# Moving the per-item scatter matmuls later in the expert loop, with a staged selection matrix and a warm-up Sigmoid on the Scalar engine

A Trainium2 kernel in raw Bass, reviewed for correctness before it was run.

## The reference

~~~python
import math
import jax, jax.numpy as jnp
from jax import lax
import numpy as np
D_MODEL = 1024
BATCH = 1
SEQ = 256
DEPTH = 1
N_DIFF_HEADS = 8
DIFF_HEAD_DIM = 64
DIFF_V_DIM = 2 * DIFF_HEAD_DIM
DIFF_WIDTH = N_DIFF_HEADS * DIFF_V_DIM
POOL_WINDOWS = (2, 4, 8, 16)
N_POOL_GROUPS = len(POOL_WINDOWS)
POOL_GROUP_DIM = 128
POOL_WIDTH = N_POOL_GROUPS * POOL_GROUP_DIM
N_BRANCHES = 2
IN_COLS = 3 * DIFF_WIDTH + POOL_WIDTH + N_BRANCHES * D_MODEL
ROPE_THETA = 500000.0
ROT_DIM = DIFF_HEAD_DIM // 4
Q_BLOCK = 128
N_EXPERTS = 32
TOP_K = 4
D_FF_EXPERT = D_MODEL
SWIGLU_ALPHA = 1.702
SWIGLU_LIMIT = 7.0
NORM_EPS = 1e-6
SUBLN_EPS = 1e-5
N_MOD = 6
NEG_BIG = -1e30
kernel_name = "hybrid_diffattn_pool_moe_block"
def _lambda_init(layer):
    return 0.8 - 0.6 * math.exp(-0.3 * layer)
def _rmsnorm(x, g, eps=NORM_EPS):
    xf = x.astype(jnp.float32)
    y = xf * lax.rsqrt(jnp.mean(xf * xf, axis=-1, keepdims=True) + eps)
    return (y * g.astype(jnp.float32)).astype(x.dtype)
def _partial_rope(t, positions):
    half = ROT_DIM // 2
    inv_freq = ROPE_THETA ** (-jnp.arange(half, dtype=jnp.float32) * 2.0 / ROT_DIM)
    ang = positions.astype(jnp.float32)[:, :, None] * inv_freq
    cos = jnp.cos(ang)[:, :, None, None, :]
    sin = jnp.sin(ang)[:, :, None, None, :]
    tf = t.astype(jnp.float32)
    t1, t2, rest = tf[..., :half], tf[..., half:ROT_DIM], tf[..., ROT_DIM:]
    out = jnp.concatenate([t1 * cos - t2 * sin, t2 * cos + t1 * sin, rest], axis=-1)
    return out.astype(t.dtype)
def _diff_attention(q, k, v, lam):
    B, S, H = q.shape[:3]
    nb = S // Q_BLOCK
    scale = DIFF_HEAD_DIM ** -0.5
    qt = q.transpose(3, 0, 2, 1, 4)
    kt = k.transpose(3, 0, 2, 1, 4)
    vt = v.transpose(0, 2, 1, 3)
    qb = qt.reshape(2, B, H, nb, Q_BLOCK, DIFF_HEAD_DIM).transpose(3, 0, 1, 2, 4, 5)
    kpos = jnp.arange(S)
    def block(args):
        qi, i = args
        qpos = i * Q_BLOCK + jnp.arange(Q_BLOCK)
        mask = kpos[None, :] <= qpos[:, None]
        s = jnp.einsum('cbhqd,cbhkd->cbhqk', qi, kt, preferred_element_type=jnp.float32) * scale
        s = jnp.where(mask, s, NEG_BIG)
        p = jax.nn.softmax(s, axis=-1)
        a = p[0] - lam * p[1]
        return jnp.einsum('bhqk,bhkd->bhqd', a.astype(vt.dtype), vt)
    o = lax.map(block, (qb, jnp.arange(nb)))
    return o.transpose(1, 0, 3, 2, 4).reshape(B, S, H, DIFF_V_DIM)
def _multiscale_pool(u, w_pool, pool_scale):
    B, S, _ = u.shape
    uf = u.astype(jnp.float32)
    cs = jnp.cumsum(uf, axis=1)
    t = jnp.arange(S)
    outs = []
    for g, w in enumerate(POOL_WINDOWS):
        sl = slice(g * POOL_GROUP_DIM, (g + 1) * POOL_GROUP_DIM)
        csg = cs[:, :, sl]
        lower = jnp.pad(csg[:, :S - w], ((0, 0), (w, 0), (0, 0)))
        count = jnp.minimum(t + 1, w).astype(jnp.float32)[None, :, None]
        outs.append((csg - lower) / count - uf[:, :, sl])
    d = jnp.stack(outs, axis=2)
    y = jnp.einsum('bsgc,gcd->bsgd', d, w_pool.astype(jnp.float32)).reshape(B, S, POOL_WIDTH)
    return (y * pool_scale.astype(jnp.float32)).astype(u.dtype)
def _clamped_swiglu(z):
    gate, up = z[..., ::2], z[..., 1::2]
    gate = jnp.minimum(gate, SWIGLU_LIMIT)
    up = jnp.clip(up, -SWIGLU_LIMIT, SWIGLU_LIMIT)
    return gate * jax.nn.sigmoid(SWIGLU_ALPHA * gate) * (up + 1.0)
def _moe(h, w_router, b_router, w1, b1, w2, b2):
    B, S, D = h.shape
    ht = h.reshape(B * S, D)
    logits = (ht @ w_router + b_router).astype(jnp.float32)
    top_v, top_i = lax.top_k(logits, TOP_K)
    top_w = jax.nn.softmax(top_v, axis=-1)
    comb = jnp.einsum('tk,tke->te', top_w, jax.nn.one_hot(top_i, N_EXPERTS, dtype=jnp.float32)).astype(h.dtype)
    y = jnp.zeros_like(ht)
    for e in range(N_EXPERTS):
        a = _clamped_swiglu(ht @ w1[e] + b1[e])
        y = y + comb[:, e:e + 1] * (a @ w2[e] + b2[e])
    return y.reshape(B, S, D)
def setup_inputs(seed: int = 0) -> dict:
    key = jax.random.key(seed)
    ks = jax.random.split(key, 26)
    L, D, E, F = DEPTH, D_MODEL, N_EXPERTS, D_FF_EXPERT
    def nrm(k, shape, s):
        return jax.random.normal(k, shape, jnp.float32) * s
    x = nrm(ks[0], (BATCH, SEQ, D), 1.0)
    c = nrm(ks[1], (BATCH, D), 1.0)
    positions = (jax.random.randint(ks[2], (BATCH, 1), 0, 1024) + jnp.arange(SEQ)[None, :]).astype(jnp.int32)
    return {
        "x": x,
        "c": c,
        "positions": positions,
        "w_ada": nrm(ks[3], (L, D, N_MOD * D), D ** -0.5),
        "b_ada": nrm(ks[4], (L, N_MOD * D), 0.01),
        "g_pre_mix": 1.0 + nrm(ks[5], (L, D), 0.05),
        "w_in": nrm(ks[6], (L, D, IN_COLS), D ** -0.5),
        "lambda_q1": nrm(ks[7], (L, DIFF_HEAD_DIM), 0.1),
        "lambda_k1": nrm(ks[8], (L, DIFF_HEAD_DIM), 0.1),
        "lambda_q2": nrm(ks[9], (L, DIFF_HEAD_DIM), 0.1),
        "lambda_k2": nrm(ks[10], (L, DIFF_HEAD_DIM), 0.1),
        "g_subln": 1.0 + nrm(ks[11], (L, DIFF_V_DIM), 0.05),
        "w_pool": nrm(ks[12], (L, N_POOL_GROUPS, POOL_GROUP_DIM, POOL_GROUP_DIM), POOL_GROUP_DIM ** -0.5),
        "pool_scale": 1.0 + nrm(ks[13], (L, POOL_WIDTH), 0.1),
        "w_proj_a": nrm(ks[14], (L, DIFF_WIDTH, D), DIFF_WIDTH ** -0.5),
        "w_proj_b": nrm(ks[15], (L, POOL_WIDTH, D), POOL_WIDTH ** -0.5),
        "w_out": nrm(ks[16], (L, D, D), D ** -0.5),
        "g_post_mix": 1.0 + nrm(ks[17], (L, D), 0.05),
        "g_pre_ffn": 1.0 + nrm(ks[18], (L, D), 0.05),
        "w_router": nrm(ks[19], (L, D, E), D ** -0.5),
        "b_router": nrm(ks[20], (L, E), 0.01),
        "w_exp1": nrm(ks[21], (L, E, D, 2 * F), D ** -0.5),
        "b_exp1": nrm(ks[22], (L, E, 2 * F), 0.01),
        "w_exp2": nrm(ks[23], (L, E, F, D), F ** -0.5),
        "b_exp2": nrm(ks[24], (L, E, D), 0.01),
        "g_post_ffn": 1.0 + nrm(ks[25], (L, D), 0.05),
    }
def reference(x, c, positions, w_ada, b_ada, g_pre_mix, w_in, lambda_q1, lambda_k1, lambda_q2, lambda_k2,
              g_subln, w_pool, pool_scale, w_proj_a, w_proj_b, w_out, g_post_mix, g_pre_ffn,
              w_router, b_router, w_exp1, b_exp1, w_exp2, b_exp2, g_post_ffn):
    B, S, D = x.shape
    H = N_DIFF_HEADS
    o_k = DIFF_WIDTH
    o_v = 2 * DIFF_WIDTH
    o_u = 3 * DIFF_WIDTH
    o_g = 3 * DIFF_WIDTH + POOL_WIDTH
    for l in range(DEPTH):
        mod = jax.nn.silu(c) @ w_ada[l] + b_ada[l]
        sh1, sc1, gt1, sh2, sc2, gt2 = [m[:, None, :] for m in jnp.split(mod, N_MOD, axis=-1)]
        h = _rmsnorm(x, g_pre_mix[l]) * (1.0 + sc1) + sh1
        z = h @ w_in[l]
        q = z[..., :o_k].reshape(B, S, H, 2, DIFF_HEAD_DIM)
        k = z[..., o_k:o_v].reshape(B, S, H, 2, DIFF_HEAD_DIM)
        v = z[..., o_v:o_u].reshape(B, S, H, DIFF_V_DIM)
        u = z[..., o_u:o_g]
        gates = jax.nn.sigmoid(z[..., o_g:].astype(jnp.float32)).astype(x.dtype)
        gate_a, gate_b = gates[..., :D], gates[..., D:]
        q = _partial_rope(q, positions)
        k = _partial_rope(k, positions)
        lam_init = _lambda_init(l)
        lam = (jnp.exp(jnp.sum(lambda_q1[l].astype(jnp.float32) * lambda_k1[l].astype(jnp.float32)))
               - jnp.exp(jnp.sum(lambda_q2[l].astype(jnp.float32) * lambda_k2[l].astype(jnp.float32)))
               + lam_init)
        o = _diff_attention(q, k, v, lam)
        o = _rmsnorm(o, g_subln[l], SUBLN_EPS) * (1.0 - lam_init)
        y_a = o.reshape(B, S, DIFF_WIDTH) @ w_proj_a[l]
        y_b = _multiscale_pool(u, w_pool[l], pool_scale[l]) @ w_proj_b[l]
        mixed = (gate_a * y_a + gate_b * y_b) @ w_out[l]
        x = x + gt1 * _rmsnorm(mixed, g_post_mix[l])
        h = _rmsnorm(x, g_pre_ffn[l]) * (1.0 + sc2) + sh2
        f = _moe(h, w_router[l], b_router[l], w_exp1[l], b_exp1[l], w_exp2[l], b_exp2[l])
        x = x + gt2 * _rmsnorm(f, g_post_ffn[l])
    return x
_drawn_inputs = setup_inputs
def setup_inputs(seed=0):
    import zlib
    import numpy as np
    out = dict(_drawn_inputs(seed))
    spreads = {}
    factors = {'lambda_k1': 64.832,
     'lambda_q2': 3.535,
     'lambda_k2': 12.501,
     'b_router': 3.191,
     'b_exp1': 8.0,
     'b_exp2': 8.0,
     'lambda_q1': 18.384}
    for name, (base, spread) in spreads.items():
        noise = np.random.default_rng([zlib.crc32(name.encode()), seed]).standard_normal(out[name].shape)
        drawn = base * np.exp(spread * noise) if base else spread * noise
        out[name] = __import__('jax').numpy.asarray(drawn.astype(out[name].dtype))
    for name, factor in factors.items():
        out[name] = (out[name] * factor).astype(out[name].dtype)
    return out
~~~

## The kernel before

This version passed the check below.

Parts that the change does not touch are left out, as marked.

~~~python
from contextlib import ExitStack
import numpy as np
import concourse.bass as bass
from concourse import mybir
F32 = mybir.dt.float32
I32 = mybir.dt.int32
F32R = mybir.dt.float32r
BF16 = mybir.dt.bfloat16
ALU = mybir.AluOpType
ACT = mybir.ActivationFunctionType
AX = mybir.AxisListType
P = 128
D = 1024
T = 256
NT = T // P
KD = D // P
H = 8
DH = 64
DV = 2 * DH
NG = 4
POOL_W = NG * P
WINDOWS = (2, 4, 8, 16)
ROT = DH // 4
HALF = ROT // 2
THETA = 500000.0
E = 32
TOPK = 4
FF = 1024
FB = FF // P
ALPHA = 1.702
LIMIT = 7.0
EPS = 1e-6
SUB_EPS = 1e-5
LAM_INIT = 0.2
SCALE = DH ** -0.5
BIG = 1e30
IN_COLS = 3 * D + POOL_W + 2 * D
PI = float(np.float32(np.pi))
SLOTS = 128
MAX_ROUNDS = T // SLOTS
assert MAX_ROUNDS == 2
ITEMS = E + TOPK * T // SLOTS + 1
COLS = 512
NSLOT = 4
RAW_SLOTS = 3
SLOT = KD * COLS
C_IDENT = 0
C_MASK = C_IDENT + P
C_TRI = C_MASK + 2 * P
C_IOTA = C_TRI + P
C_FREQ = C_IOTA + P
C_COLS = C_FREQ + HALF
# ... lines 53 to 69 left out
ADA_COLS = [0, 1, 2, 3]
# ... lines 71 to 73 left out
N_IN = IN_COLS // COLS
CHUNKS = ([("ada", b) for b in ADA_COLS] + [("in", b) for b in range(N_IN)]
          + [("ada", b) for b in ADA_GATE1 + ADA_COLS2 + ADA_GATE2]
          + [("pa", 0), ("pa", 1), ("pb", 0), ("out", 0), ("out", 1)])
NPRE = len(CHUNKS)
W1_CHUNKS = 4
W2_CHUNKS = 2
CH = W1_CHUNKS + W2_CHUNKS
KH = KD // 2
HALF_CHUNK = KH * COLS
HI_RING, LO_RING = 4, 3
HALVES = 2 * CH
PARTS = 3
Z_EARLY = 7
FILLS = ([(("in", b), tt) for b in range(Z_EARLY, N_IN) for tt in range(NT)]
         + [(("ada", b), None) for b in ADA_GATE1 + ADA_COLS2 + ADA_GATE2])
FILL_CHUNKS = {c for c, _ in FILLS}
FILL_LAST = {c: f for f, (c, _) in enumerate(FILLS)}
FILL_ACT = NT * (N_IN - Z_EARLY)
UNITS = H * NT
assert len(FILLS) == UNITS
R_BADA, R_C = 0, 48
R_GPM, R_GPF = R_C + KD, R_C + 2 * KD
R_PS = R_C + 3 * KD
R_GSUB = R_PS + NG
R_ALL = R_GSUB + 1
SENTINEL = -3.0e38
TAKEN = -3.3e38
# ... lines 102 to 108 left out
TURN_PARTS = turn_parts()
def block_kernel(nc, A, out):
    w_ada, w_in = A["w_ada"][0], A["w_in"][0]
    w1, w2 = A["w_exp1"][0], A["w_exp2"][0]
    with ExitStack() as ctx:
        def sb(name, shape, dt=F32):
            return ctx.enter_context(nc.sbuf_tensor(name, shape, dt))
        def sem(name):
            return ctx.enter_context(nc.semaphore(name))
# ... lines 118 to 120 left out
        gt = sb("gt", [P, 2, D])
        ones = sb("ones", [P, P])
        st = sb("st", [P, 16])
        root = sb("root", [P, 3, NT * H])
# ... lines 125 to 145 left out
        def pre(name, shape, dt=F32):
            return before.enter_context(nc.sbuf_tensor(name, shape, dt))
# ... lines 148 to 152 left out
            u = pre("u", [P, NT, POOL_W])
            gates = pre("gates", [P, NT, 2 * D])
            rows = pre("rows", [R_ALL, P])
            colsT = pre("colsT", [P, R_ALL])
            mod2 = pre("mod2", [P, 2 * KD])
            sig_c = pre("sig_c", [P, KD])
            silu_c = pre("silu_c", [P, KD])
            silu_rep = pre("silu_rep", [P, KD, P])
            mod = pre("mod", [P, 4, KD])
            pos_i = pre("pos_i", [P, NT], I32)
            pos_f = pre("pos_f", [P, NT])
            ang = pre("ang", [P, 3, NT, HALF])
            cs = pre("cs", [P, 2, NT, HALF])
            junk = pre("junk", [P, D])
            gsub = pre("gsub", [P, 1])
            o_sq = pre("o_sq", [P, 2, DV])
            lams = pre("lams", [P, 4, DH])
            lam = pre("lam", [P, 4])
            sm = pre("sm", [P, 2, 2, T])
            out_ss = pre("out_ss", [P, 2 * NT])
            nbias = pre("nbias", [P, 2, 2])
            rsum = pre("rsum", [P, 2, 2])
            rinv = pre("rinv", [P, 2, 2])
            attT = pre("attT", [P, 2, NT, P])
            ss_h = pre("ss_h", [P, NT, H])
            wr = pre("wr", [P, KD, E])
            br = pre("br", [P, E])
            top8 = pre("top8", [P, NT, 8])
            repl = pre("repl", [P, NT, E + 8])
            negtop = pre("negtop", [P, NT])
            wsum = pre("wsum", [P, NT])
        w_hi = sb("w_hi", [P, HI_RING, HALF_CHUNK], F32R)
        w_lo = sb("w_lo", [P, LO_RING, HALF_CHUNK], F32R)
        xe_hi = sb("xe_hi", [P, KD, SLOTS], F32R)
        xe_lo = sb("xe_lo", [P, KD, SLOTS], F32R)
        act_t = sb("act_t", [P, FF])
        aT_hi = sb("aT_hi", [P, FB, SLOTS], F32R)
        aT_lo = sb("aT_lo", [P, FB, SLOTS], F32R)
        zg = sb("zg", [P, COLS // 2])
        zu = sb("zu", [P, COLS // 2])
        sg = sb("sg", [P, COLS // 2])
        ye_hi = sb("ye_hi", [P, D], F32R)
        ye_lo = sb("ye_lo", [P, D], F32R)
        selT = sb("selT", [P, T], F32R)
        wslot = sb("wslot", [P, 1])
        ps = [ctx.enter_context(nc.psum_tensor(f"ps{b}", [P, COLS], F32)) for b in range(4)]
        ps_s = [ctx.enter_context(nc.psum_tensor(f"pss{b}", [P, 2, COLS], F32)) for b in range(2)]
        def bank(b):
            return ps[b - 4][:, :] if b >= 4 else ps_s[b // 2][:, b % 2, :]
        qk_flat = qk[:, :, :].rearrange("p a b -> p (a b)")
        xn = qk_flat[:, 0:NT * D].rearrange("p (a b) -> p a b", a=NT)
        o = xn
        mixed = xn
        mg = qk_flat[:, NT * D:2 * NT * D].rearrange("p (a b) -> p a b", a=NT)
        h2 = mg
        gpost = mg
        qkT_flat = qkT[:, :, :].rearrange("p a b -> p (a b)")
        squares = qkT_flat[:, 0:2 * NT * COLS].rearrange("p (a b) -> p a b", a=2 * NT)
        oT = qkT[:, 0:KD, :]
        g_flat = gates[:, :, :].rearrange("p a b -> p (a b)")
        dT = g_flat[:, 0:NG * T].rearrange("p (g t) -> p g t", g=NG)
        b1raw = v[:, :, :].rearrange("p a b -> p (a b)")[0:PARTS * E, :]
        wpool = g_flat[:, 1536:2048].rearrange("p (g d) -> p g d", g=NG)
        bands = g_flat[:, 2048:4096].rearrange("p (a g t) -> p a g t", a=NT, g=NG)
        yT = u[:, :, :].rearrange("p a b -> p (a b)").rearrange("p (g t) -> p g t", g=NG)
        b2 = g_flat[0:E, 3072:4096]
        y_sb = ring[:, 0, 0:NT * D].rearrange("p (a b) -> p a b", a=NT)
        y_junk = ring[:, 1, 0:D]
        ident = consts[:, C_IDENT:C_IDENT + P]
        def raw_chunk(j):
            return ring[:, j % RAW_SLOTS, :]
        chunk_loaded = [sem(f"chunk{j}_loaded") for j in range(CH)]
        slot_loaded = [sem(f"slot{s}_loaded") for s in range(NSLOT)]
        rows_loaded = sem("rows_loaded")
        x_loaded = sem("x_loaded")
        pos_loaded = sem("pos_loaded")
        b1_loaded = sem("b1_loaded")
        head_loaded = sem("head_loaded")
        vec_loaded = sem("vec_loaded")
        rows_turned = sem("rows_turned")
        cols_ready = sem("cols_ready")
        csig_ready = sem("csig_ready")
        silu_ready = sem("silu_ready")
        mod_done = sem("mod_done")
        ang_ready = sem("ang_ready")
        trig_ready = sem("trig_ready")
        xn_ready = sem("xn_ready")
        x_turned = sem("x_turned")
        hT_ready = sem("hT_ready")
        z_done = sem("z_done")
# ... lines 243 to 268 left out
        gates_ready = sem("gates_ready")
        proj_a_done = sem("proj_a_done")
        proj_b_done = sem("proj_b_done")
        mg_ready = sem("mg_ready")
        m_turned = sem("m_turned")
        mT_ready = sem("mT_ready")
        out_done = sem("out_done")
        out_squared = sem("out_squared")
        n2_ready = sem("n2_ready")
        n2_turned = sem("n2_turned")
        h2T_ready = sem("h2T_ready")
        h2_back = sem("h2_back")
        h2_part1 = sem("h2_part1")
        h2_ready = sem("h2_ready")
        logits_done = sem("logits_done")
        mask_ready = sem("mask_ready")
        ex_ready = sem("ex_ready")
        comb_ready = sem("comb_ready")
        comb_turned = sem("comb_turned")
        combT_ready = sem("combT_ready")
        places_done = sem("places_done")
        items_ready = sem("items_ready")
        rounds_ready = sem("rounds_ready")
        rounds_summed = sem("rounds_summed")
        before_ready = sem("before_ready")
        before_done = sem("before_done")
        tables_ready = sem("tables_ready")
        pool_step = sem("pool_step")
        half_done = sem("half_done")
        hi_ready = sem("hi_ready")
        lo_ready = sem("lo_ready")
        l1_used = sem("l1_used")
        gate_ready = sem("gate_ready")
        sig_ready = sem("sig_ready")
        a_ready = sem("a_ready")
        a_turned = sem("a_turned")
        aT_hi_ready = sem("aT_hi_ready")
        aT_lo_ready = sem("aT_lo_ready")
        gathered = sem("gathered")
        xe_hi_ready = sem("xe_hi_ready")
        xe_lo_ready = sem("xe_lo_ready")
        onehot_ready = sem("onehot_ready")
        sel_turned = sem("sel_turned")
        sel_ready = sem("sel_ready")
        ye_hi_ready = sem("ye_hi_ready")
        ye_lo_ready = sem("ye_lo_ready")
        y_done = sem("y_done")
        y_squared = sem("y_squared")
        dve_step = sem("dve_step")
        prel_ready = sem("prel_ready")
        y_ready = sem("y_ready")
        g_act_ready = sem("g_act_ready")
        b1_ready = sem("b1_ready")
        stored = sem("stored")
        block = ctx.enter_context(nc.Block())
        @block.sync
        def _(sp):
            def source(kind, b):
                if kind == "ada":
                    return w_ada[:, b * COLS:(b + 1) * COLS].rearrange("(k p) n -> p k n", p=P)
                if kind == "in":
                    return w_in[:, b * COLS:(b + 1) * COLS].rearrange("(k p) n -> p k n", p=P)
                if kind == "pa":
                    return A["w_proj_a"][0][:, b * COLS:(b + 1) * COLS].rearrange("(k p) n -> p k n", p=P)
                if kind == "pb":
                    return A["w_proj_b"][0].rearrange("(k p) n -> p k n", p=P)
                return A["w_out"][0][:, b * COLS:(b + 1) * COLS].rearrange("(k p) n -> p k n", p=P)
            def wait_used(n):
                kind, b = CHUNKS[n]
                if kind == "ada" and b in ADA_COLS:
                    sp.wait_ge(mod_done, b + 1)
                elif kind == "in" and b < Z_EARLY:
                    sp.wait_ge(z_done, NT * (b + 1))
                elif (kind, b) in FILL_CHUNKS:
                    sp.wait_ge(fill_done, FILL_LAST[(kind, b)] + 1)
                elif kind == "pa":
                    sp.wait_ge(proj_a_done, NT * (b + 1))
                elif kind == "pb":
                    sp.wait_ge(proj_b_done, 2 * NT)
                else:
                    sp.wait_ge(out_done, NT + b + 1)
            def load_expert(e, j):
                if j < W1_CHUNKS:
                    src = w1[bass.ds(e, 1), :, j * COLS:(j + 1) * COLS]
                else:
                    src = w2[bass.ds(e, 1), :, (j - W1_CHUNKS) * COLS:(j - W1_CHUNKS + 1) * COLS]
                sp.dma_start(raw_chunk(j).rearrange("p (k n) -> p k n", n=COLS), src.rearrange("a (k p) n -> p (a k) n", p=P)).then_inc(chunk_loaded[j], 16)
            for dst, src in (
                (rows[R_BADA:R_BADA + 48, :], A["b_ada"].rearrange("a (r p) -> (a r) p", p=P)),
                (rows[R_C:R_C + KD, :], A["c"].rearrange("a (r p) -> (a r) p", p=P)),
                (rows[R_GPM:R_GPM + KD, :], A["g_pre_mix"].rearrange("a (r p) -> (a r) p", p=P)),
# ... lines 360 to 405 left out
            sp.wait_ge(items_ready, 1)
            last_item = sp.value_load(last_i[0:1, 0:1], min_val=E - 1, max_val=ITEMS - 2)
            with sp.Fori(0, last_item) as n:
                e = sp.value_load(item_e_i[0:1, bass.ds(n + 1, 1)], min_val=0, max_val=E - 1)
                for j in range(CH):
# ... lines 411 to 417 left out
        def _(pe):
# ... lines 419 to 566 left out
            product(bank(5)[:, 0:E], lambda s: tri, lambda s: mask[:, 0, :], 1)
            product(bank(5)[:, E:2 * E], lambda s: (ones[:, :], tri)[s], lambda s: mask[:, s, :], 2)
            product(bank(5)[0:E, 2 * E:2 * E + 1], lambda s: mask[:, s, :], lambda s: ones[:, 0:1], NT
                    ).then_inc(places_done, 1)
            pe.wait_ge(rounds_ready, 1)
            nc.tensor.matmul(bank(4)[0:E, 4 * E:4 * E + 1], tri[0:E, 0:E], rounds[:, :], start=True, stop=True
                             ).then_inc(rounds_summed, 1)
            pe.wait_ge(before_ready, 1)
            nc.tensor.matmul(bank(5)[:, 4 * E:4 * E + 2 * ITEMS + 1], ones[0:E, :], before_n[:, :], start=True, stop=True
                             ).then_inc(before_done, 1)
            def gather(count, half):
                pe.wait_ge(onehot_ready, count)
                for kk in range(KH):
                    k = half * KH + kk
                    for part in range(PARTS):
                        for tt in range(NT):
                            last = nc.tensor.matmul(bank(6 + half)[:, kk * SLOTS:(kk + 1) * SLOTS],
                                                    hp[:, part, tt, k * P:(k + 1) * P], onehot[:, tt, :],
                                                    start=(part == 0 and tt == 0), stop=(part == PARTS - 1 and tt == NT - 1))
                last.then_inc(gathered, 1)
            def chunk_product(j, n, hi, lo, e):
                dst = bank(4 + j % 2)[:, :]
                if j < W1_CHUNKS:
                    nc.tensor.matmul(dst, pick[:, bass.ds(e, 1), :].rearrange("p a t -> p (a t)"),
                                     b1p[:, j * COLS:(j + 1) * COLS], start=True, stop=False)
                for half in range(2):
                    unit = 2 * j + half
                    pe.wait_ge(lo_ready, n * HALVES + (unit + 1))
                    if half and j == W1_CHUNKS:
                        pe.wait_ge(aT_hi_ready, n * 2 + 2)
                        pe.wait_ge(aT_lo_ready, n * 2 + 2)
                    for kk in range(KH):
                        k = half * KH + kk
                        w_h = w_hi[:, unit % HI_RING, kk * COLS:(kk + 1) * COLS]
                        w_l = w_lo[:, unit % LO_RING, kk * COLS:(kk + 1) * COLS]
                        nc.tensor.matmul(dst, hi[:, k, :], w_h, start=(k == 0 and j >= W1_CHUNKS), stop=False)
                        nc.tensor.matmul(dst, hi[:, k, :], w_l, start=False, stop=False)
                        last = nc.tensor.matmul(dst, lo[:, k, :], w_h, start=False, stop=(k == KD - 1))
                    last.then_inc(half_done, 1)
            def turn_activations(j, n):
                pe.wait_ge(a_ready, n * W1_CHUNKS + (j + 1))
                for f in range(2 * j, 2 * j + 2):
                    last = nc.tensor.transpose(bank(6 + j // 2)[:, (f % 4) * SLOTS:(f % 4 + 1) * SLOTS],
                                               act_t[:, f * P:(f + 1) * P], ident)
                if j % 2:
                    last.then_inc(a_turned, 1)
            def scatter(last_one):
                for i in range(2 * NT):
                    tt, half = i // 2, i % 2
                    for part in (ye_hi, ye_lo):
                        last = nc.tensor.matmul(bank(i)[:, :], selT[:, tt * P:(tt + 1) * P],
                                                part[:, half * COLS:(half + 1) * COLS], start=False,
                                                stop=last_one and part is ye_lo, skip_group_check=True)
                if last_one:
                    last.then_inc(y_done, 1)
            pe.wait_ge(comb_ready, 1)
            for tt in range(NT):
                last = nc.tensor.transpose(bank(4)[0:E, tt * P:(tt + 1) * P], comb[:, tt, :], ident)
            last.then_inc(comb_turned, 1)
            for half in range(2):
                gather(1, half)
            pe.wait_ge(combT_ready, 1)
            pe.wait_ge(b2_loaded, 16)
            pe.wait_ge(h2_ready, 4)
            for i in range(2 * NT):
                tt, half = i // 2, i % 2
                nc.tensor.matmul(bank(i)[:, :], combT[:, tt * P:(tt + 1) * P],
                                 b2[:, half * COLS:(half + 1) * COLS], start=True, stop=False, skip_group_check=True)
            pe.wait_ge(items_ready, 1)
            pe.wait_ge(tables_ready, 1)
            last_item = pe.value_load(last_i[0:1, 0:1], min_val=E - 1, max_val=ITEMS - 2)
            def item(n, ahead):
                e = pe.value_load(item_e_i[0:1, bass.ds(n, 1)], min_val=0, max_val=E - 1)
                pe.wait_ge(xe_hi_ready, n * 2 + 2)
                pe.wait_ge(xe_lo_ready, n * 2 + 2)
                for j in range(W1_CHUNKS):
                    if j < 2:
                        pe.wait_ge(ye_lo_ready, n * 2 + (j + 1))
                    else:
                        pe.wait_ge(l1_used, n * W1_CHUNKS + (j - 1))
                    chunk_product(j, n, xe_hi, xe_lo, e)
                    if j == 1:
                        pe.wait_ge(sel_ready, n + 1)
                        scatter(False)
                        for tt in range(NT):
                            nc.tensor.matmul(bank(7)[:, tt * P:(tt + 1) * P], onehot[:, tt, :], ident_b[:, :],
                                             start=True, stop=True)
                        for part in range(PARTS):
                            for tt in range(NT):
                                last = nc.tensor.matmul(bank(7)[:, T:T + 1], onehot[:, tt, :], cp[:, tt, part, bass.ds(e, 1)],
                                                        start=(part == 0 and tt == 0),
                                                        stop=(part == PARTS - 1 and tt == NT - 1))
                        last.then_inc(sel_turned, 1)
                    if j >= 1:
                        if j == 3:
                            pe.wait_ge(sel_ready, n + 2)
                        turn_activations(j - 1, n)
                if ahead:
                    pe.wait_ge(aT_hi_ready, n * 2 + 1)
                    pe.wait_ge(aT_lo_ready, n * 2 + 1)
                    gather(n + 2, 0)
                turn_activations(3, n)
                for j in range(W1_CHUNKS, CH):
                    pe.wait_ge(l1_used, n * W1_CHUNKS + (j - 1))
                    if j == W1_CHUNKS:
                        pe.wait_ge(aT_hi_ready, n * 2 + 1)
                        pe.wait_ge(aT_lo_ready, n * 2 + 1)
                    chunk_product(j, n, aT_hi, aT_lo, e)
                    if ahead and j == W1_CHUNKS:
                        gather(n + 2, 1)
            with pe.Fori(0, last_item) as n:
                item(n, True)
            item(last_item, False)
            pe.wait_ge(ye_lo_ready, last_item * 2 + 4)
            pe.wait_ge(sel_ready, last_item + 2)
            scatter(True)
        @block.scalar
        def _(act):
            def copy(dst, src):
                return nc.scalar.activation(dst, src, ACT.Copy)
            act.wait_ge(cols_ready, 1)
            nc.scalar.activation(sig_c[:, :], colsT[:, R_C:R_C + KD], ACT.Sigmoid).then_inc(csig_ready, 1)
            act.wait_ge(ang_ready, 1)
            nc.scalar.activation(cs[:, :, :, :], ang[:, 0:2, :, :], ACT.Sin).then_inc(trig_ready, 1)
            for i in range(Z_EARLY * NT):
                b, tt = i // NT, i % NT
                act.wait_ge(z_done, i + 1)
                if i == 4 * NT:
                    act.wait_ge(b1_ready, 1)
                if i == 0:
                    act.wait_ge(x_turned, 4)
                dst = (qk[:, tt, b * COLS:(b + 1) * COLS] if b < 4 else
                       v[:, tt, (b - 4) * COLS:(b - 3) * COLS] if b < 6 else u[:, tt, :])
                copy(dst, bank(i % 4)[:, :]).then_inc(z_copied, 1)
            for j in range(8):
                act.wait_ge(qk_turned, j + 1)
                copy(qkT[:, 2 * j:2 * j + 2, :], bank(4 + j % 4)[:, :]).then_inc(qkT_ready, 1)
            for r, gain in enumerate(("g_post_mix", "g_post_ffn")):
                act.dma_start(gpost[:, r, :], A[gain].broadcast_to((P, D))).then_inc(gpost_loaded, 16)
            for j in range(2):
                act.wait_ge(pool_done, j + 1)
                copy(dT[:, 2 * j:2 * j + 2, :], bank(j)[:, :]).then_inc(pool_copied, 1)
            act.wait_ge(lam_sums, 1)
            nc.scalar.activation(lam[:, 2:4], lam[:, 0:2], ACT.Exp).then_inc(lam_exp, 1)
            def exponents(i):
                n = (i % NT + 1) * P
# ... lines 713 to 718 left out
            for i in range(UNITS + 2):
                if i < UNITS:
                    exponents(i)
                if i < FILL_ACT:
                    b, tt = FILLS[i][0][1] - Z_EARLY, FILLS[i][1]
                    act.wait_ge(fill_done, i + 1)
                    copy(gates[:, tt, b * COLS:(b + 1) * COLS], bank(6 + i % 2)[:, :]).then_inc(fill_act, 1)
                if 1 <= i <= UNITS:
                    j = i - 1
                    n = j % NT + 1
                    act.wait_ge(att_turned, j + 1)
                    if j >= 2:
                        act.wait_ge(pv_done, j - 1)
                    copy(attT[:, j % 2, 0:n, :], bank(4)[:, 0:n * P]).then_inc(attT_ready, 1)
                if i >= 2:
                    j = i - 2
                    h, tt = j // NT, j % NT
                    act.wait_ge(pv_done, j + 1)
                    nc.scalar.activation(o_sq[:, j % 2, :], bank(5)[:, 0:DV], ACT.Square,
                                         accum_out=ss_h[:, tt, h:h + 1])
                    copy(o[:, tt, h * DV:(h + 1) * DV], bank(5)[:, 0:DV]).then_inc(o_copied, 1)
            for tt in range(NT):
                nc.scalar.activation(gates[:, tt, :], gates[:, tt, :], ACT.Sigmoid).then_inc(gates_ready, 1)
            for j in range(4):
                act.wait_ge(o_turned, j + 1)
                nc.scalar.activation(oT[:, 2 * j:2 * j + 2, :], bank(4 + j)[:, :], ACT.Copy,
                                     scale=gsub[:, 0:1]).then_inc(oT_ready, 1)
            for j in range(4):
                act.wait_ge(m_turned, j + 1)
                copy(hT[:, 2 * j:2 * j + 2, :], bank(4 + j)[:, :]).then_inc(mT_ready, 1)
            for i in range(2 * NT):
                act.wait_ge(out_done, i + 1)
                nc.scalar.activation(squares[:, i, :], bank(i)[:, :], ACT.Square,
                                     accum_out=out_ss[:, i:i + 1]).then_inc(out_squared, 1)
            for j in range(4):
                act.wait_ge(h2_back, j + 1)
                copy(hp[:, 0, :, 2 * j * P:(2 * j + 2) * P], bank(j)[:, :].rearrange("p (t c) -> p t c", t=NT)
                     ).then_inc(h2_part1, 1)
            act.wait_ge(mg_ready, 2 * NT)
            act.dma_start(b2, A["b_exp2"][0]).then_inc(b2_loaded, 16)
            act.wait_ge(mask_ready, 1)
            for tt in range(NT):
                nc.scalar.activation(ex[:, tt, :], logit[:, tt, 0:E], ACT.Exp,
                                     bias=negtop[:, tt:tt + 1]).then_inc(ex_ready, 1)
            act.wait_ge(comb_turned, 1)
            copy(combT[:, :], bank(4)[0:E, 0:T]).then_inc(combT_ready, 1)
            def rounded_weights(unit, n):
                j, half = unit // 2, unit % 2
                if half == 0:
                    if j < CH:
                        act.wait_ge(chunk_loaded[j], n * 16 + 16)
                    else:
                        act.wait_ge(chunk_loaded[j - CH], n * 16 + 32)
                if unit >= HI_RING:
                    act.wait_ge(half_done, n * HALVES + (unit - HI_RING + 1))
                nc.scalar.activation(w_hi[:, unit % HI_RING, :],
                                     raw_chunk(j)[:, half * HALF_CHUNK:(half + 1) * HALF_CHUNK],
                                     ACT.Copy).then_inc(hi_ready, 1)
            def rounded_tokens(count, half):
                act.wait_ge(gathered, count)
                copy(xe_hi[:, half * KH:(half + 1) * KH, :], bank(6 + half)[:, :]).then_inc(xe_hi_ready, 1)
            for unit in range(3):
                rounded_weights(unit, 0)
            for half in range(2):
                rounded_tokens(half + 1, half)
            for unit in range(3, 5):
                rounded_weights(unit, 0)
            act.wait_ge(items_ready, 1)
            last_item = act.value_load(last_i[0:1, 0:1], min_val=E - 1, max_val=ITEMS - 2)
            def item(n, ahead):
                def sigmoid(j):
                    act.wait_ge(gate_ready, n * W1_CHUNKS + (j + 1))
                    nc.scalar.activation(sg[:, :], zg[:, :], ACT.Sigmoid, scale=ALPHA).then_inc(sig_ready, 1)
                def weights(unit):
                    if ahead or unit < HALVES:
                        rounded_weights(unit, n)
                for j in range(CH):
                    if j == 3:
                        sigmoid(j)
                    weights(2 * j + 5)
                    if j < 3:
                        sigmoid(j)
                    if j == 1:
                        act.wait_ge(sel_turned, n + 1)
                        copy(wslot[:, :], bank(7)[:, T:T + 1])
                        copy(selT[:, :], bank(7)[:, 0:T]).then_inc(sel_ready, 1)
                        act.wait_ge(sel_ready, n + 2)
                    if j == 2:
                        act.wait_ge(a_turned, n * 2 + 1)
                        copy(aT_hi[:, 0:FB // 2, :], bank(6)[:, :]).then_inc(aT_hi_ready, 1)
                    if j == 3:
                        if ahead:
                            rounded_tokens(n * 2 + 3, 0)
                        act.wait_ge(a_turned, n * 2 + 2)
                        copy(aT_hi[:, FB // 2:FB, :], bank(7)[:, :]).then_inc(aT_hi_ready, 1)
                    if j >= W1_CHUNKS:
                        half = j - W1_CHUNKS
                        act.wait_ge(half_done, n * HALVES + (2 * j + 2))
                        nc.scalar.activation(ye_hi[:, half * COLS:(half + 1) * COLS], bank(4 + half)[:, :], ACT.Copy,
                                             scale=wslot[:, 0:1]).then_inc(ye_hi_ready, 1)
                    if ahead and j == W1_CHUNKS:
                        rounded_tokens(n * 2 + 4, 1)
                    weights(2 * j + 6)
            with act.Fori(0, last_item) as n:
                item(n, True)
            item(last_item, False)
            act.wait_ge(y_done, 1)
            for tt in range(NT):
                nc.scalar.activation(y_junk, ps_s[tt][:, :, :].rearrange("p a b -> p (a b)"), ACT.Square,
                                     accum_out=st[:, 6 + tt:7 + tt]).then_inc(y_squared, 1)
                act.wait_ge(y_squared, tt + 1)
        @block.vector
        def _(dve):
            steps = [0]
            def step(ins):
                steps[0] += 1
                ins.then_inc(dve_step, 1)
                dve.wait_ge(dve_step, steps[0])
            def inverse_rms(ss, width, eps):
                n = int(np.prod(ss.shape[1:]))
                v_, r_, t_ = (root[:, k, 0:n] for k in range(3))
                step(nc.vector.tensor_scalar(v_, ss, 1.0 / width, eps, ALU.mult, ALU.add))
                step(nc.vector.tensor_scalar(t_.bitcast(I32), v_.bitcast(I32), 1, None, ALU.logical_shift_right))
                step(nc.vector.tensor_scalar(r_.bitcast(I32), t_.bitcast(I32), -1.0, float(0x5F3759DF),
                                             ALU.mult, ALU.add))
                step(nc.vector.tensor_scalar(v_, v_, -0.5, None, ALU.mult))
                for dst in (r_, r_, ss):
                    step(nc.vector.tensor_tensor(t_, r_, r_, ALU.mult))
                    step(nc.vector.tensor_tensor(t_, t_, v_, ALU.mult))
                    step(nc.vector.scalar_tensor_tensor(dst, t_, 1.5, r_, ALU.add, ALU.mult))
            def rms(src, at):
                for tt in range(NT):
                    step(nc.vector.tensor_tensor_reduce(junk[:, :], src[:, tt, :], src[:, tt, :], 1.0, 0.0,
                                                        ALU.mult, ALU.add, st[:, at + tt:at + tt + 1]))
                inverse_rms(st[:, at:at + NT], D, EPS)
            dve.wait_ge(rows_turned, 1)
            nc.vector.tensor_scalar(gsub[:, :], bank(0)[:, R_GSUB:R_GSUB + 1], 1.0 - LAM_INIT, None, ALU.mult)
            nc.vector.tensor_copy(colsT[:, :], bank(0)[:, 0:R_ALL]).then_inc(cols_ready, 1)
            dve.wait_ge(cols_ready, 1)
            dve.wait_ge(csig_ready, 1)
            step(nc.vector.tensor_tensor(silu_c[:, :], sig_c[:, :], colsT[:, R_C:R_C + KD], ALU.mult))
            nc.vector.tensor_copy(silu_rep[:, :, :], silu_c[:, :].unsqueeze(2).broadcast_to((P, KD, P))
                                  ).then_inc(silu_ready, 1)
            dve.wait_ge(x_loaded, 16 * NT)
            rms(x, 0)
            for tt in range(NT):
                nc.vector.tensor_scalar(xn[:, tt, :], x[:, tt, :], st[:, tt:tt + 1], None, ALU.mult).then_inc(xn_ready, 1)
            dve.wait_ge(pos_loaded, 16)
            step(nc.vector.tensor_copy(pos_f[:, :], pos_i[:, :]))
            a0, a1, a2 = ang[:, 0, :, :], ang[:, 1, :, :], ang[:, 2, :, :]
            freq = consts[:, C_FREQ:C_FREQ + HALF]
            for tt in range(NT):
                step(nc.vector.tensor_scalar(ang[:, 0, tt, :], freq, pos_f[:, tt:tt + 1], None, ALU.mult))
            ROUND = 1.5 * 2.0 ** 23
# ... lines 873 to 1010 left out
            step(nc.vector.memset(logit[:, :, E:E + 8], SENTINEL))
            step(nc.vector.memset(ones[:, :], 1.0))
            dve.wait_ge(logits_done, 1)
            step(nc.vector.tensor_tensor(logit[:, :, 0:E], bank(4)[:, 0:NT * E].rearrange("p (t e) -> p t e", t=NT),
# ... lines 1015 to 1078 left out
            nc.vector.memset(ye_lo[:, :].bitcast(F32), 0.0).then_inc(ye_lo_ready, 2)
            nc.vector.memset(selT[:, :].bitcast(F32), 0.0).then_inc(sel_ready, 1)
            dve.wait_ge(ye_lo_ready, 2)
            dve.wait_ge(sel_ready, 1)
            last_item = dve.value_load(last_i[0:1, 0:1], min_val=E - 1, max_val=ITEMS - 2)
            def rest_weights(unit, n):
                j, half = unit // 2, unit % 2
# ... lines 1086 to 1100 left out
            def item(n, ahead):
# ... lines 1102 to 1104 left out
                def clamp(j):
                    dve.wait_ge(half_done, n * HALVES + (2 * j + 2))
                    if j:
                        dve.wait_ge(a_ready, n * W1_CHUNKS + j)
                    z = bank(4 + j % 2)[:, :]
                    nc.vector.tensor_scalar(zg[:, :], z[:, 0:COLS:2], LIMIT, None, ALU.min).then_inc(gate_ready, 1)
                    nc.vector.tensor_scalar(zu[:, :], z[:, 1:COLS:2], LIMIT, -LIMIT, ALU.min, ALU.max
                                            ).then_inc(l1_used, 1)
                def activate(j):
                    dve.wait_ge(sig_ready, n * W1_CHUNKS + (j + 1))
                    dve.wait_ge(gate_ready, n * W1_CHUNKS + (j + 1))
                    dve.wait_ge(l1_used, n * W1_CHUNKS + (j + 1))
                    nc.vector.tensor_tensor(zg[:, :], zg[:, :], sg[:, :], ALU.mult).then_inc(g_act_ready, 1)
                    dve.wait_ge(g_act_ready, n * W1_CHUNKS + (j + 1))
                    nc.vector.scalar_tensor_tensor(act_t[:, j * 2 * P:(j + 1) * 2 * P], zu[:, :], 1.0, zg[:, :],
                                                   ALU.add, ALU.mult).then_inc(a_ready, 1)
# ... lines 1121 to 1134 left out
                for j in range(CH):
# ... lines 1136 to 1145 left out
                    elif j == 3:
# ... lines 1147 to 1152 left out
                        weights(2 * j + 5)
                    elif j == W1_CHUNKS:
                        weights(2 * j + 4)
                        if ahead:
                            rest_tokens(n * 2 + 4, 1)
                        weights(2 * j + 5)
                    else:
# ... lines 1160 to 1162 left out
                        weights(2 * j + 5)
            with dve.Fori(0, last_item) as n:
                item(n, True)
            item(last_item, False)
            dve.wait_ge(y_squared, NT)
            inverse_rms(st[:, 6:6 + NT], D, EPS)
# ... lines 1169 to 1194 left out
_INS = ["x", "c", "positions", "w_ada", "b_ada", "g_pre_mix", "w_in", "lambda_q1", "lambda_k1", "lambda_q2",
        "lambda_k2", "g_subln", "w_pool", "pool_scale", "w_proj_a", "w_proj_b", "w_out", "g_post_mix", "g_pre_ffn",
        "w_router", "b_router", "w_exp1", "b_exp1", "w_exp2", "b_exp2", "g_post_ffn"]
def kernel(**inputs):
    import concourse.bacc as bacc
    from concourse.bass_utils import run_bass_kernel_spmd
    nc = bacc.Bacc("TRN2", target_bir_lowering=False, num_devices=1)
    arrays, aps = {}, {}
    inputs["shape_constants"] = shape_constants()
    inputs["pool_bands"] = pool_bands()
    for name in _INS + ["shape_constants", "pool_bands"]:
        a = np.ascontiguousarray(inputs[name])
        arrays[f"in_{name}_dram"] = a
        aps[name] = nc.dram_tensor(f"in_{name}_dram", a.shape, mybir.dt.from_np(a.dtype), kind="ExternalInput").ap()
    out = nc.dram_tensor("out_dram", (1, T, D), F32, kind="ExternalOutput").ap()
# ... lines 1210 to 1213 left out
~~~

## The change

The scatter of the previous item's output into the y accumulators moves from just after the second first-layer chunk to just before the last activation transposes, where it gives the Tensor engine work while it would otherwise wait. The previous `selT` therefore has to live longer, so the new selection is first copied out of PSUM into `sel_next` and reaches `selT` only once the scatter has reported through `scattered`. The semaphore `sel_copied` now says that bank 7 is free, and `scattered` also replaces `y_done`. A one-column Sigmoid into `warm` at the head of each item brings the activation table in early.

~~~diff
--- before.py
+++ after.py
@@ -193,9 +193,11 @@
         sg = sb("sg", [P, COLS // 2])
         ye_hi = sb("ye_hi", [P, D], F32R)
         ye_lo = sb("ye_lo", [P, D], F32R)
         selT = sb("selT", [P, T], F32R)
+        sel_next = sb("sel_next", [P, T])
         wslot = sb("wslot", [P, 1])
+        warm = sb("warm", [P, 1])
         ps = [ctx.enter_context(nc.psum_tensor(f"ps{b}", [P, COLS], F32)) for b in range(4)]
         ps_s = [ctx.enter_context(nc.psum_tensor(f"pss{b}", [P, 2, COLS], F32)) for b in range(2)]
         def bank(b):
             return ps[b - 4][:, :] if b >= 4 else ps_s[b // 2][:, b % 2, :]
@@ -309,11 +311,12 @@
         xe_lo_ready = sem("xe_lo_ready")
         onehot_ready = sem("onehot_ready")
         sel_turned = sem("sel_turned")
         sel_ready = sem("sel_ready")
+        sel_copied = sem("sel_copied")
         ye_hi_ready = sem("ye_hi_ready")
         ye_lo_ready = sem("ye_lo_ready")
-        y_done = sem("y_done")
+        scattered = sem("scattered")
         y_squared = sem("y_squared")
         dve_step = sem("dve_step")
         prel_ready = sem("prel_ready")
         y_ready = sem("y_ready")
@@ -616,10 +619,9 @@
                     for part in (ye_hi, ye_lo):
                         last = nc.tensor.matmul(bank(i)[:, :], selT[:, tt * P:(tt + 1) * P],
                                                 part[:, half * COLS:(half + 1) * COLS], start=False,
                                                 stop=last_one and part is ye_lo, skip_group_check=True)
-                if last_one:
-                    last.then_inc(y_done, 1)
+                last.then_inc(scattered, 1)
             pe.wait_ge(comb_ready, 1)
             for tt in range(NT):
                 last = nc.tensor.transpose(bank(4)[0:E, tt * P:(tt + 1) * P], comb[:, tt, :], ident)
             last.then_inc(comb_turned, 1)
@@ -645,10 +647,8 @@
                     else:
                         pe.wait_ge(l1_used, n * W1_CHUNKS + (j - 1))
                     chunk_product(j, n, xe_hi, xe_lo, e)
                     if j == 1:
-                        pe.wait_ge(sel_ready, n + 1)
-                        scatter(False)
                         for tt in range(NT):
                             nc.tensor.matmul(bank(7)[:, tt * P:(tt + 1) * P], onehot[:, tt, :], ident_b[:, :],
                                              start=True, stop=True)
                         for part in range(PARTS):
@@ -658,14 +658,16 @@
                                                         stop=(part == PARTS - 1 and tt == NT - 1))
                         last.then_inc(sel_turned, 1)
                     if j >= 1:
                         if j == 3:
-                            pe.wait_ge(sel_ready, n + 2)
+                            pe.wait_ge(sel_copied, n + 1)
                         turn_activations(j - 1, n)
                 if ahead:
                     pe.wait_ge(aT_hi_ready, n * 2 + 1)
                     pe.wait_ge(aT_lo_ready, n * 2 + 1)
                     gather(n + 2, 0)
+                pe.wait_ge(sel_ready, n + 1)
+                scatter(False)
                 turn_activations(3, n)
                 for j in range(W1_CHUNKS, CH):
                     pe.wait_ge(l1_used, n * W1_CHUNKS + (j - 1))
                     if j == W1_CHUNKS:
@@ -791,8 +793,9 @@
                     nc.scalar.activation(sg[:, :], zg[:, :], ACT.Sigmoid, scale=ALPHA).then_inc(sig_ready, 1)
                 def weights(unit):
                     if ahead or unit < HALVES:
                         rounded_weights(unit, n)
+                nc.scalar.activation(warm[:, :], ones[:, 0:1], ACT.Sigmoid)
                 for j in range(CH):
                     if j == 3:
                         sigmoid(j)
                     weights(2 * j + 5)
@@ -800,18 +803,21 @@
                         sigmoid(j)
                     if j == 1:
                         act.wait_ge(sel_turned, n + 1)
                         copy(wslot[:, :], bank(7)[:, T:T + 1])
-                        copy(selT[:, :], bank(7)[:, 0:T]).then_inc(sel_ready, 1)
-                        act.wait_ge(sel_ready, n + 2)
+                        copy(sel_next[:, :], bank(7)[:, 0:T]).then_inc(sel_copied, 1)
+                        act.wait_ge(sel_copied, n + 1)
                     if j == 2:
                         act.wait_ge(a_turned, n * 2 + 1)
                         copy(aT_hi[:, 0:FB // 2, :], bank(6)[:, :]).then_inc(aT_hi_ready, 1)
                     if j == 3:
                         if ahead:
                             rounded_tokens(n * 2 + 3, 0)
                         act.wait_ge(a_turned, n * 2 + 2)
                         copy(aT_hi[:, FB // 2:FB, :], bank(7)[:, :]).then_inc(aT_hi_ready, 1)
+                    if j == W1_CHUNKS:
+                        act.wait_ge(scattered, n + 1)
+                        copy(selT[:, :], sel_next[:, :]).then_inc(sel_ready, 1)
                     if j >= W1_CHUNKS:
                         half = j - W1_CHUNKS
                         act.wait_ge(half_done, n * HALVES + (2 * j + 2))
                         nc.scalar.activation(ye_hi[:, half * COLS:(half + 1) * COLS], bank(4 + half)[:, :], ACT.Copy,
@@ -821,9 +827,9 @@
                     weights(2 * j + 6)
             with act.Fori(0, last_item) as n:
                 item(n, True)
             item(last_item, False)
-            act.wait_ge(y_done, 1)
+            act.wait_ge(scattered, last_item + 2)
             for tt in range(NT):
                 nc.scalar.activation(y_junk, ps_s[tt][:, :, :].rearrange("p a b -> p (a b)"), ACT.Square,
                                      accum_out=st[:, 6 + tt:7 + tt]).then_inc(y_squared, 1)
                 act.wait_ge(y_squared, tt + 1)
~~~

## The check

The check is the build for the chip, then a run in the instruction-level simulator with its race detector on. The run must end, and the outputs must be finite and agree with the reference within bounds. The ways it can end:

A. it passes
B. a data race: two accesses to the same memory (SBUF, PSUM or DRAM) that nothing orders, a PSUM bank conflict among them
C. a semaphore race: a wait that different increments can meet, or an increment or clear that is not ordered with a wait and can change what the wait sees
D. deadlock or hang: instructions wait on each other for ever, whether the build finds the cycle, the simulator stops, or the run times out
E. NaN or inf turns up in an output or on the way
F. wrong values: finite, but they differ from the reference by more than the check allows
G. a read of memory that was never written or still holds another tile's data, or an access out of bounds
H. the build refuses the kernel: no space, an operand or instruction that the hardware rules do not allow, or a check of the builder such as low-precision accumulation
I. the chip stops the program with an error

## The review, before the run

**`selT` (least trusted, because its lifetime changed).** The Vector engine's memset brings `sel_ready` to 1. Item n on the Tensor engine waits `pe.wait_ge(sel_ready, n + 1)`, scatters with item n-1's selection, and raises `scattered` to n+1. The Scalar engine at j == 4 waits `act.wait_ge(scattered, n + 1)`, writes `selT`, and raises `sel_ready` to n+2.
- Item 0 reads the zeros; item 1 waits for 2, which item 0 supplied.
- The tail waits for `last_item + 2`, the value after the last item.
- Scatters total (last_item + 1) + 1, matching `act.wait_ge(scattered, last_item + 2)`.
- The initial memset is ordered before the first Scalar write through the Tensor engine. No increment can run ahead of a wait for a lower value.

**`ye_hi` and `ye_lo`.** The scatter in item n reads item n-1's values. The wait `ye_lo_ready, n * 2 + (j + 1)` at j = 1 asks for 2n+2, which is the memset's 2 plus 2 per finished item. The next `ye_hi` write waits for `half_done` 12n+10, raised by chunk 4, which follows the scatter in program order. `ye_lo` subtracts a `ye_hi` already signalled, so it is later still.

**`sel_next` and `wslot`.** The Scalar engine waits on its own `sel_copied, n + 1`. This covers both copies, as the old `sel_ready` wait did. The VectorE page of the Trainium skill warns that same-engine program order does not make a read after a write safe; this wait closes that case. The next write of either needs `sel_turned` n+2. The Tensor engine raises that only after `ye_lo_ready` 2n+4, which follows the `selT` copy and the `wslot` reads.

**Bank 7.** `turn_activations(2, n)` overwrites it after `pe.wait_ge(sel_copied, n + 1)`, the same event as before under a new name. The selection transposes at j = 1 lose the `sel_ready` wait in front of them. Earlier bank 7 readers are still covered by `xe_hi_ready` and `xe_lo_ready` at 2n+2. In item 0, Vector setup is covered by `ye_lo_ready` 2, raised just before the `selT` memset, and tables by `tables_ready`.

**Banks 0 to 3.** Only the Tensor engine touches them inside the loop. The b2 matmuls start them, and every scatter uses `start=False`. The Trainium skill's PSUM page says a start clears the written bits of its own bank only, so starts in banks 4 to 7 do not disturb the sums. Additions arrive in the same item order. The final squares wait for the last scatter.

**Deadlock.** The scatter needs only the previous item's `sel_ready`. The Scalar wait for `scattered` comes after `weights(13)`, which for a looping item already needs chunk 4 complete, hence the scatter. In the last item that weight unit is skipped, and the scatter needs nothing from the Scalar engine beyond j = 3. No cycle appears. An omitted Vector wait on `sel_ready` n+2 before j = 4 would break this, but `wslot` is naturally ordered by `ye_hi_ready`.

**`warm`.** It reads `ones`, set by a Vector memset before the routing matmuls and before `items_ready`. Nothing reads `warm`. Successive writes are separated by the `sel_copied` wait.

**Numerics and dtypes.** The selection is 0 or 1, so passing it through F32 before F32R changes nothing. `selT` is still written as F32R.

**Space and names.** The additions are 1 KiB plus 4 bytes per partition, and one net semaphore. They come after the early-phase tensors are freed and are first written after `items_ready`. The persistent buffers are partly hidden, so the total cannot be summed. All visible uses of `y_done` are replaced.

Chances: A 90%, B 2%, C 1%, D 2%, E 0.5%, F 1%, G 0.5%, H 3%, I 0%.
Forecast: A.

## The result

The version passed the check.

## An earlier try

An earlier version of this change read memory that it had not written, or went out of bounds:

~~~text
RuntimeError: Attempt to read data for sbuf tensor wslot (id: 83) accessed memory that's uninitialized
~~~

From that version to this one:

~~~diff
--- before.py
+++ after.py
@@ -190,18 +190,19 @@
         aT_lo = sb("aT_lo", [P, FB, SLOTS], F32R)
         zg = sb("zg", [P, COLS // 2])
         zu = sb("zu", [P, COLS // 2])
         sg = sb("sg", [P, COLS // 2])
         ye_hi = sb("ye_hi", [P, D], F32R)
         ye_lo = sb("ye_lo", [P, D], F32R)
         selT = sb("selT", [P, T], F32R)
         sel_next = sb("sel_next", [P, T])
         wslot = sb("wslot", [P, 1])
+        warm = sb("warm", [P, 1])
         ps = [ctx.enter_context(nc.psum_tensor(f"ps{b}", [P, COLS], F32)) for b in range(4)]
         ps_s = [ctx.enter_context(nc.psum_tensor(f"pss{b}", [P, 2, COLS], F32)) for b in range(2)]
         def bank(b):
             return ps[b - 4][:, :] if b >= 4 else ps_s[b // 2][:, b % 2, :]
         qk_flat = qk[:, :, :].rearrange("p a b -> p (a b)")
         xn = qk_flat[:, 0:NT * D].rearrange("p (a b) -> p a b", a=NT)
         o = xn
         mixed = xn
         mg = qk_flat[:, NT * D:2 * NT * D].rearrange("p (a b) -> p a b", a=NT)
@@ -787,19 +788,19 @@
             act.wait_ge(items_ready, 1)
             last_item = act.value_load(last_i[0:1, 0:1], min_val=E - 1, max_val=ITEMS - 2)
             def item(n, ahead):
                 def sigmoid(j):
                     act.wait_ge(gate_ready, n * W1_CHUNKS + (j + 1))
                     nc.scalar.activation(sg[:, :], zg[:, :], ACT.Sigmoid, scale=ALPHA).then_inc(sig_ready, 1)
                 def weights(unit):
                     if ahead or unit < HALVES:
                         rounded_weights(unit, n)
-                nc.scalar.activation(sg[:, 0:1], wslot[:, :], ACT.Sigmoid)
+                nc.scalar.activation(warm[:, :], ones[:, 0:1], ACT.Sigmoid)
                 for j in range(CH):
                     if j == 3:
                         sigmoid(j)
                     weights(2 * j + 5)
                     if j < 3:
                         sigmoid(j)
                     if j == 1:
                         act.wait_ge(sel_turned, n + 1)
                         copy(wslot[:, :], bank(7)[:, T:T + 1])
~~~

## Which parts matter

Each of these was run through the same check:

- the change without its part at lines 795 to 805 (from `for j in range(CH):`) of the kernel before: deadlocked ("DeadlockException: Deadlock detected! / simulate(): machine quiescent with 7 timeline(s) still parked — deadlock: /   core 0 I-1283: parked on SemWait { wait: SyncWait { sync_type: semaphore, id: 197, ant_name: Some("sel_copied"), wait_mode: sem_ge_reg, wait_value: None, wait_reg: Some("PE_tmp_1279") }, receive_overhead_ns: 12 }")

## Why

**`selT`: read late, written later.** In each item the Tensor engine now scatters after chunk 3, using the previous item's selection. The chain is as follows:
- The memset brings `sel_ready` to 1.
- Item n waits `pe.wait_ge(sel_ready, n + 1)`, scatters, and `last.then_inc(scattered, 1)` brings `scattered` to n+1.
- The Scalar engine at j == 4 waits `act.wait_ge(scattered, n + 1)`, copies `sel_next` into `selT`, and brings `sel_ready` to n+2.

Item 0 therefore scatters zeros and leaves 2 for item 1. The loop and the tail item give last_item + 1 scatters. The final `scatter(True)` makes last_item + 2, which is the value in `act.wait_ge(scattered, last_item + 2)`. Asking for last_item + 1 there would let the squares read banks 0 to 3 before the last addition (not run).

In code order the Tensor engine scatters before `turn_activations(3, n)`, whose `a_turned` the Scalar engine already awaits at j == 3. The in-loop `scattered` wait thus looks implied by an earlier one. No run settles whether it is needed.

**`sel_next` and the release of bank 7.** The old code wrote `selT` at j == 1, before the new scatter position. Writing it there with the scatter moved would overwrite the previous selection before its use (not run in isolation). The copy now goes to `sel_next` and raises `sel_copied`.

On the Tensor engine, `pe.wait_ge(sel_copied, n + 1)` at j == 3 stands before `turn_activations(2, n)` overwrites bank 7. Its only producer is the Scalar engine's copy at j == 1.

The run without lines 795 to 805 removes that producer, and the simulator stops with a timeline "parked on SemWait" for `sel_copied`. The register is `PE_tmp_1279`, so the waiter is the Tensor engine. At n = 0 the wait asks for 1 and nothing increments the semaphore. This is a missing producer, not a cycle of two engines.

**Reads after writes on the Scalar engine.** `act.wait_ge(sel_copied, n + 1)` follows the copies to `wslot` and `sel_next`. It covers the later `scale=wslot[:, 0:1]` and the later read of `sel_next`. The next overwrite needs `sel_turned` n+2. The Tensor engine raises that only after `ye_lo_ready` 2n+4, hence after item n's `ye_hi` writes, which follow the `selT` copy.

**`ye_hi` and `ye_lo`.** The scatter reads item n-1's values, covered by the wait for `ye_lo_ready` 2n+2 at j == 1. The next `ye_hi` write waits for `half_done` 12n+10, which comes after the scatter in Tensor order.

**The warm-up Sigmoid.** The earlier try read `wslot[:, :]` at the head of the item, but the first write to `wslot` is at j == 1 of that same item. On trip 0 it was unwritten, and the simulator said so: "wslot (id: 83) accessed memory that's uninitialized". Reading `ones[:, 0:1]`, which a memset fills during setup, removed the error. The result goes to `warm`, which nobody reads.

**Values.** Additions into banks 0 to 3 keep their item order, and a 0/1 selection passes unchanged through F32 on its way to F32R.

**Not settled.** The lines that raise `items_ready` and most of the Vector item are left out, so the Vector reads of `wslot` and the step from `ye_lo_ready` back to the `ye_hi` writes rest on the passing run. No run shows whether the staging buffer alone is necessary, nor what time is gained.

## On a chip

Nothing shown was run on a chip, so time saved by the later scatter and the early Sigmoid is open. The Trainium skill's PSUM page says that a slip in the written bits gives wrong numbers with no error on hardware. By the code, banks 0 to 3 hold open sums through the whole loop with starts only in banks 4 to 7, so no such slip is visible.

## The review in hindsight

The forecast was right. The deciding step was counting `sel_ready` and `scattered` from the memset through the tail: "Scatters total (last_item + 1) + 1". Naming `selT` as the place of least trust fits the change. Checking that `warm` reads "`ones`, set by a Vector memset" covered the very place where the earlier try failed on `wslot`, although the review named no such variant.

One argument was loose. "The scatter needs only the previous item's `sel_ready`" leaves out the waits in front of it in Tensor order. In a looping item these include `pe.wait_ge(aT_hi_ready, n * 2 + 1)`, which the Scalar engine meets at j == 2, before its wait for `scattered`. The conclusion holds, but the proof should list them.

The review also used `weights(13)` to show that the Scalar wait is harmless in looping items. A tighter order was visible: `turn_activations(3, n)` follows the scatter, and the Scalar engine already waits for its `a_turned` at j == 3, in the last item too. The remark on a possible Vector wait on `sel_ready` concerned lines left out and could not be closed by reading.

## What to carry to other kernels

When an instruction is added only to warm something up, check that its input is written before the first trip: a buffer whose first write comes later in the same loop body is unwritten on trip 0, as the `wslot` version showed. When a wait is moved to a new semaphore, find the line that raises it and check the count for n = 0, because a wait for 1 or more whose producer is missing parks its engine the first time it is reached, as the run without the `sel_copied` copy showed. When a consumer moves later, list the next writer of each buffer it reads and the wait that holds that writer back.
